# A change to a kernel

A Trainium2 kernel in Tile. Each change is traced through the code before it is run; then its result is given, and at the end why.

## The inputs

From the reference program:

~~~python
D_MODEL = 2048
BATCH = 1
SEQ = 256
DEPTH = 1
CTX_LEN = 256
GRID_W = 64
ATTN_HEADS = 8
ATTN_HEAD_DIM = 64
ATTN_VALUE_DIM = 2 * ATTN_HEAD_DIM
ATTN_WIDTH = ATTN_HEADS * ATTN_VALUE_DIM
QK_WIDTH = 2 * ATTN_HEADS * ATTN_HEAD_DIM
ROPE_THETA = 10000.0
Q_BLOCK = 128
POOL_WINDOWS = (2, 4, 8, 16)
POOL_GROUPS = len(POOL_WINDOWS)
POOL_WIDTH = D_MODEL // 2
POOL_GROUP_DIM = POOL_WIDTH // POOL_GROUPS
N_BRANCHES = 2
D_FF = 4 * D_MODEL
EPS = 1e-6
Q_OFF = 0
K_OFF = Q_OFF + QK_WIDTH
V_OFF = K_OFF + QK_WIDTH
P_OFF = V_OFF + ATTN_WIDTH
G_OFF = P_OFF + POOL_WIDTH
IN_WIDTH = G_OFF + N_BRANCHES * D_MODEL
kernel_name = "hybrid_diffattn_pool_dit_layer"
_drawn_inputs = setup_inputs
def setup_inputs(seed: int = 0) -> dict:
    key = jax.random.key(seed)
    ks = jax.random.split(key, 24)
    f32 = jnp.float32
    def nrm(k, shape, scale):
        return jax.random.normal(k, shape, f32) * scale
    return {
        "x": nrm(ks[0], (BATCH, SEQ, D_MODEL), 1.0),
        "c": nrm(ks[1], (BATCH, D_MODEL), 1.0),
        "ctx": nrm(ks[2], (BATCH, CTX_LEN, D_MODEL), 1.0),
        "c_ctx": nrm(ks[3], (D_MODEL,), 1.0),
        "w_mod": nrm(ks[4], (DEPTH, D_MODEL, 6 * D_MODEL), D_MODEL ** -0.5),
        "b_mod": nrm(ks[5], (DEPTH, 6 * D_MODEL), 0.02),
        "norm_attn_w": 1.0 + nrm(ks[6], (DEPTH, D_MODEL), 0.1),
        "w_in": nrm(ks[7], (DEPTH, D_MODEL, IN_WIDTH), D_MODEL ** -0.5),
        "q_norm_w": 1.0 + nrm(ks[8], (DEPTH, ATTN_HEAD_DIM), 0.1),
        "k_norm_w": 1.0 + nrm(ks[9], (DEPTH, ATTN_HEAD_DIM), 0.1),
        "lambda_q1": nrm(ks[10], (DEPTH, ATTN_HEAD_DIM), 0.1),
        "lambda_k1": nrm(ks[11], (DEPTH, ATTN_HEAD_DIM), 0.1),
        "lambda_q2": nrm(ks[12], (DEPTH, ATTN_HEAD_DIM), 0.1),
        "lambda_k2": nrm(ks[13], (DEPTH, ATTN_HEAD_DIM), 0.1),
        "subln_w": 1.0 + nrm(ks[14], (DEPTH, ATTN_VALUE_DIM), 0.1),
        "pool_w": nrm(ks[15], (DEPTH, POOL_GROUPS, POOL_GROUP_DIM, POOL_GROUP_DIM), POOL_GROUP_DIM ** -0.5),
        "pool_scale": 1.0 + nrm(ks[16], (DEPTH, POOL_WIDTH), 0.1),
        "w_a_up": nrm(ks[17], (DEPTH, ATTN_WIDTH, D_MODEL), ATTN_WIDTH ** -0.5),
        "w_b_up": nrm(ks[18], (DEPTH, POOL_WIDTH, D_MODEL), POOL_WIDTH ** -0.5),
        "w_o": nrm(ks[19], (DEPTH, D_MODEL, D_MODEL), D_MODEL ** -0.5),
        "norm_mlp_w": 1.0 + nrm(ks[20], (DEPTH, D_MODEL), 0.1),
        "w_ff1": nrm(ks[21], (DEPTH, D_MODEL, D_FF), D_MODEL ** -0.5),
        "w_ff2": nrm(ks[22], (DEPTH, D_FF, D_MODEL), D_FF ** -0.5),
    }
def setup_inputs(seed=0):
    import zlib
    import numpy as np
    out = dict(_drawn_inputs(seed))
    spreads = {}
    factors = {'q_norm_w': 4.508,
     'k_norm_w': 3.719,
     'lambda_q1': 200.0,
     'lambda_q2': 158.096,
     'lambda_k2': 8.0}
    for name, (base, spread) in spreads.items():
        noise = np.random.default_rng([zlib.crc32(name.encode()), seed]).standard_normal(out[name].shape)
        drawn = base * np.exp(spread * noise) if base else spread * noise
        out[name] = __import__('jax').numpy.asarray(drawn.astype(out[name].dtype))
    for name, factor in factors.items():
        out[name] = (out[name] * factor).astype(out[name].dtype)
    return out
~~~

## The kernel

This version passes the check below. Parts that the changes do not touch are left out, as marked.

~~~python
# ... lines 1 to 4 stand in the diff
import concourse.tile as tile
from concourse import mybir
from concourse._compat import with_exitstack
F32 = mybir.dt.float32
F32R = mybir.dt.float32r
AF = mybir.ActivationFunctionType
ALU = mybir.AluOpType
AX = mybir.AxisListType
P = 128
D = 2048
KT = D // P
T = 256
NH = 8
EPS = 1e-6
LAM0 = 0.8 - 0.6 * math.exp(0.0)
SQ_MAX = 3.39e38
SUM_MAX = 3.385e38
WINDOWS = (2, 4, 8, 16)
PRM = {}
_o = 0
for _n, _w in (("ident", 128), ("c", 16), ("cc", 16), ("bsa", 16), ("bca", 16), ("nw", 16),
               ("pscale", 8), ("subln", 1), ("edge", 60)):
    PRM[_n] = (_o, _o + _w)
    _o += _w
PRM_W = _o
PRQ = {}
_o = 0
for _n, _w in (("cos", 128), ("sin", 128), ("wq", 64), ("wk", 64), ("lq1", 64), ("lk1", 64),
               ("lq2", 64), ("lk2", 64)):
    PRQ[_n] = (_o, _o + _w)
    _o += _w
PRQ_W = _o
@with_exitstack
def layer(ctx: ExitStack, tc, a, out):
    nc = tc.nc
    pool = ctx.enter_context(tc.tile_pool(name="sb", bufs=1))
    psum = ctx.enter_context(tc.tile_pool(name="ps", bufs=8, space=bass.MemoryType.PSUM))
    act, vec, pe, gp = nc.scalar, nc.vector, nc.tensor, nc.gpsimd
    def bank(name):
        return psum.tile([P, 512], F32, tag="ps", name=name)
    def work(name, shape=None, dt=F32):
        return pool.tile(shape or [P, 512], dt, tag="w2", name=name, bufs=7)
    def s16(name, shape, dt=F32):
        return pool.tile(shape, dt, tag="s16", name=name, bufs=7)
    def s8(name, shape, dt=F32):
        return pool.tile(shape, dt, tag="s8", name=name, bufs=2)
    def small(name, n):
# ... lines 52 to 57 stand in the diff
    def later(n, fn):
        waiting.append([n, fn])
    def tick():
        for w in waiting:
            w[0] -= 1
        while waiting:
            due = [w for w in waiting if w[0] <= 0]
            if not due:
                break
            waiting.remove(due[0])
            due[0][1]()
    def flush():
        while waiting:
            waiting.pop(0)[1]()
    def raw_chunk(src, n=1024):
        raw = pool.tile([P, n], F32, tag="raw", name="raw", bufs=5)
        nc.sync.dma_start(raw, src)
        return raw
    stream = []
    def plan(name, *idx, rate=0.0):
        stream.append(((name,) + idx, rate))
    for m in range(9):
        for i in range(8 if m < 8 else 0):
            plan("w_ca" if i < 4 else "w_sa", m, i % 4)
            if i == 0 and m > 1:
                plan("w_q", 0, m - 2)
            if i == 2 and m > 0:
                plan("w_k", 0, m - 1)
        if m == 0:
            for i in range(4):
# ... lines 88 to 123 stand in the diff
        return x1s[0]
    loaded = []
    done = [0]
    def load_next():
        key, rate = stream[len(loaded)]
        src = a[key[0]]
        for i in key[1:]:
            src = src[i]
        if key[0] in ("cT", "x"):
            dst = cT[:, 4 * key[1]:4 * key[1] + 4, :] if key[0] == "cT" else x1_tile()[:, key[1], key[2] * 512:key[2] * 512 + 512]
            nc.sync.dma_start(dst, src)
            loaded.append((key, None, None))
# ... lines 136 to 143 stand in the diff
        credit[0] += rate
        while credit[0] >= 1.0:
            credit[0] -= 1.0
            if late[0] is not None:
                next(late[0], None)
    def wchunk(*key):
        while len(loaded) < min(done[0] + 1 + AHEAD, len(stream)) or loaded[done[0]][1] is None:
            if loaded and done[0] < len(loaded) and loaded[done[0]][1] is None:
                done[0] += 1
                continue
            load_next()
        got, hi, lo = loaded[done[0]]
        assert got == key, (got, key)
        loaded[done[0]] = None
        done[0] += 1
        tick()
        return hi, lo
    def split(hi, lo, src):
        act.copy(hi, src)
        vec.tensor_sub(lo, src, hi.bitcast(F32))
    def mm3(o, l_hi, l_lo, r_hi, r_lo, start, stop):
# ... lines 165 to 178 stand in the diff
    prq = s8("prq", [P, PRQ_W])
    nc.sync.dma_start(prm, a["prm"])
    xT = s16("xT", [P, KT, T])
    cT = s16("cT", [P, KT, T])
    for i in range(4):
        nc.sync.dma_start(xT[:, 4 * i:4 * i + 4, :], a["xT"][i])
    nc.scalar.dma_start(prq, a["prq"])
    def pr(name):
        lo, hi = PRM[name]
        return prm[:, lo:hi]
    def pq(name):
# ... lines 190 to 200 stand in the diff
    vec.tensor_mul(sil.rearrange("p a k -> p (a k)"), sg, prm[:, PRM["c"][0]:PRM["cc"][1]])
    cv = s8("cv", [P, KT, P], F32R)
    vec.memset(cv.bitcast(F32), 0.0)
    silk = sil.rearrange("p a k -> p k a")
    act.copy(cv[:, :, 0:2], silk)
    vec.tensor_sub(cv[:, :, 2:4], silk, cv[:, :, 0:2].bitcast(F32))
    b1 = small("b1", 16)
    vec.tensor_scalar(b1, pr("bca"), 1.0, None, ALU.add)
    tabs = pool.tile([P, 4, 2, 64], F32, tag="tabs", name="tabs")
    wkt = pool.tile([P, 64], F32, tag="wkt", name="wkt")
    vec.tensor_copy(wkt, pq("wk"))
    for i, w in enumerate(("wq", "wk")):
        wv = pq(w)
        for t in range(2):
# ... lines 215 to 217 left out
            wr = wv.rearrange("p (a b f) -> p a b f", a=2, b=2)
            for b in range(2):
                vec.tensor_mul(so[:, :, b, :], si[:, :, b, :], wr[:, :, 1 - b, :])
    lm = work("lm", [P, 2, 64])
    lam2 = small("lam2", 2)
    for i in range(2):
        vec.tensor_mul(lm[:, i, :], pq(f"lq{i + 1}"), pq(f"lk{i + 1}"))
    vec.reduce_sum(lam2, lm, axis=AX.X)
# ... lines 226 to 228 left out
    vec.tensor_scalar(nlam, nlam, -LAM0, None, ALU.add)
    sub8 = pool.tile([P, 1], F32, tag="sub8", name="sub8")
    vec.tensor_scalar(sub8, pr("subln"), 1.0 - LAM0, None, ALU.mult)
    hL = [pairtile(f"hL{i}") for i in range(2)]
    hC = [pairtile(f"hC{i}") for i in range(2)]
    def act_slice(tiles, k, part):
        return tiles[k // 8][:, part, k % 8, :]
    def tok(tiles, k, part, t):
        return tiles[k // 8][:, part, k % 8, t * P:t * P + P]
    def mod_chunk(m, i, ps):
        hi, lo = wchunk("w_ca" if i < 4 else "w_sa", m, i % 4)
        o = ps[:, i // 4 * 256:i // 4 * 256 + 256]
        for kk in range(4):
            k = 4 * (i % 4) + kk
            sl = slice(kk * 256, kk * 256 + 256)
            pe.matmul(o, cv[:, k, :], hi[:, sl], start=(k == 0), stop=False)
            pe.matmul(o, cv[:, k, :], lo[:, sl], start=False, stop=(k == 15))
    def mod_rows(ps):
# ... lines 247 to 253 stand in the diff
        ms = small("ms", 16)
        act.copy(ms, pt[:, 0:16])
        m3 = ms.rearrange("p (i c) -> p i c", c=4)
        col = small("col", 8)
        c3 = col.rearrange("p (i c) -> p i c", c=2)
        vec.tensor_add(c3, m3[:, :, 0:2], m3[:, :, 2:4])
        ks = slice(2 * j, 2 * j + 2)
# ... lines 261 to 276 stand in the diff
        for ps, (h, t) in zip(banks, toks):
            mm3(ps, tok(h, k, 0, t), tok(h, k, 1, t), hi[:, sl], lo[:, sl], first, last)
# ... lines 279 to 290 stand in the diff
        sq = work("qsq")
# ... lines 292 to 299 stand in the diff
        m3 = m1.rearrange("p (h d) -> p h d", d=64)
        if tt < 2:
            vec.tensor_mul(m3, r3, tabs[:, tab, tt, :].unsqueeze(1).broadcast_to([P, 8, 64]))
            m2 = work("qm2")
            for ax in range(2):
                for b in range(2):
                    o = ax * 32 + b * 16
                    i = ax * 32 + (1 - b) * 16
                    vec.tensor_mul(m2.rearrange("p (h d) -> p h d", d=64)[:, :, o:o + 16], r3[:, :, i:i + 16],
                                   tabs[:, tab + 1, tt, o:o + 16].unsqueeze(1).broadcast_to([P, 8, 16]))
            gp.tensor_add(m1, m1, m2)
        else:
            vec.tensor_mul(m3, r3, wkt.unsqueeze(1).broadcast_to([P, 8, 64]))
# ... lines 313 to 379 stand in the diff
        qk_evac(qb[t], t, 0, qT, 0, 6 + t)
    ga_bc = s8("ga_bc", [P, D])
    mods = {}
# ... lines 383 to 396 stand in the diff
                nc.gpsimd.dma_start(acc[0:1, :], a["b_" + name][half])
                for k in range(KT):
                    raw = raw_chunk(a["w_" + name][half, k])
# ... lines 400 to 414 stand in the diff
        bs = [bank(f"v{g}_{t}") for t in range(4)]
        yield from xstat(("w_v", g), bs, tokens(4))
        for t in range(4):
            act.copy(v[:, t, g * 512:g * 512 + 512], bs[t])
    def k_group(g):
        bs = [bank(f"k{g}_{t}") for t in range(4)]
        yield from xstat(("w_k", g), bs, tokens(4))
        for t in range(4):
            qk_evac(bs[t], t, g, kT, 2, 2 + t)
    def q_group(g):
        bs = [bank(f"q{g}_{t}") for t in range(2)]
# ... lines 426 to 432 stand in the diff
    ob = {}
    def scores(h, qt):
        pp, mx, sm = [], small("mx", 2), small("sm2", 2)
        bs = []
        for p in range(2):
            ps = bank("sc")
            sl = slice(64 * p, 64 * p + 64)
            pe.matmul(ps, qT[sl, h, qt * P:qt * P + P], kT[sl, h, :], start=True, stop=True)
            vec.reduce_max(mx[:, p:p + 1], ps, axis=AX.X)
            bs.append(ps)
        vec.tensor_scalar(mx, mx, -0.125, None, ALU.mult)
        for p in range(2):
            e = work("e")
            act.activation(e, bs[p], AF.Exp, bias=mx[:, p:p + 1], scale=0.125, accum_out=sm[:, p:p + 1])
            pp.append(e)
# ... lines 448 to 454 stand in the diff
        if qt == 0:
# ... lines 456 to 462 stand in the diff
            ob[h // 2] = bank("ob")
        ps = ob[h // 2]
        for kc in range(4):
            pe.matmul(ps[:, (h % 2) * T:(h % 2) * T + T], v[:, kc, h * P:h * P + P], aTs[h][:, kc, :],
                      start=(kc == 0), stop=(kc == 3))
        if h % 2 == 1:
            osb = work("osb")
# ... lines 470 to 489 stand in the diff
        for u in units + [None]:
            cur = scores(*u) if u else None
            if prev is not None:
                (h, qt), at = prev
                a_transpose(h, qt, at)
                if qt == 1 and h > h0:
                    av(h - 1)
            if u is None:
                yield
                av(h1 - 1)
            prev = (u, cur)
            yield
    ybh = [None]
    diff = []
    def pooling():
        yb = pairtile("yb")
        ybh[0] = yb
        diff.clear()
        for g, w in enumerate(WINDOWS):
            ps = bank("pin")
            for i in range(2):
                for kc in range(2):
                    hi, lo = wchunk("w_p", 2 * g + i, kc)
                    for kk in range(8):
                        k = 8 * kc + kk
                        sl = slice(kk * P, kk * P + P)
# ... lines 516 to 551 stand in the diff
            for k in range(2):
                sl = slice(k * T + i * P, k * T + i * P + P)
                mm3(pd[:, i * T:i * T + T], wh[:, sl], wl[:, sl], dh[:, k * T:k * T + T],
                    dl[:, k * T:k * T + T], k == 0, k == 1)
        y = work("py", [P, 2, T])
        for i in range(2):
            act.activation(y[:, i, :], pd[:, i * T:i * T + T], AF.Copy, scale=pr("pscale")[:, 2 * g + i:2 * g + i + 1])
        split(ybh[0][:, 0, 2 * g:2 * g + 2, :], ybh[0][:, 1, 2 * g:2 * g + 2, :], y)
    mix = []
    def wstat(ps, w, f, nkc, tiles):
        for i in range(2):
            for kc in range(nkc):
                hi, lo = wchunk(w, f + i, kc)
                for kk in range(8):
                    k = 8 * kc + kk
                    sl = slice(kk * P, kk * P + P)
                    mm3(ps[:, i * T:i * T + T], hi[:, sl], lo[:, sl], act_slice(tiles, k, 0), act_slice(tiles, k, 1),
                        k == 0, k == 8 * nkc - 1)
                yield 2
    def gates():
        for fp in range(8):
            if fp % 4 == 0:
                mix.append(pairtile(f"mix{fp // 4}"))
            part = []
            for gname in ("w_ga_in", "w_gb_in"):
                pg = bank("pg")
                yield from wstat(pg, gname, 2 * fp, 2, hL)
                sgm = work("sgm")
# ... lines 580 to 586 stand in the diff
                py = bank("pyy")
                yield from wstat(py, wname, 2 * fp, 1, [oT] if wname == "w_a" else [ybh[0]])
                vec.tensor_mul(part[i], part[i], py)
            vec.tensor_add(part[0], part[0], part[1])
            k8 = (2 * fp) % 8
            m = mix[fp // 4]
            split(m[:, 0, k8:k8 + 2, :], m[:, 1, k8:k8 + 2, :], part[0].rearrange("p (a t) -> p a t", t=T))
    def run(bulk, side, every):
        n = -every
        for w in bulk:
            n += w
            while n >= every:
                n -= every
                next(side, None)
    def chain(*gens):
# ... lines 602 to 608 stand in the diff
    ssq = small("ssq8", 8)
# ... lines 610 to 624 stand in the diff
                vec.tensor_mul(tmp[t], bs[t], ga_bc[:, gs])
            for t in range(2):
                vec.tensor_add(x1[:, t, gs], tmp[t], x1[:, t, gs])
                sq = work("x1sq")
                act.activation(sq, x1[:, t, gs], AF.Square, accum_out=ssq[:, 4 * t + g:4 * t + g + 1])
# ... lines 630 to 637 stand in the diff
    def hidden2(kp):
        fs = slice(kp * T, kp * T + T)
        pt = bank("h2T")
        for t in range(2):
            vec.scalar_tensor_tensor(yt[:, t, fs], yt[:, t, fs], r2[:, t:t + 1], mods["sb"][:, 1, fs], ALU.mult, ALU.add)
            for kk in range(2):
                pe.transpose(pt[:, kk * T + t * P:kk * T + t * P + P],
                             yt[:, t, kp * T + kk * P:kp * T + kk * P + P], ident)
        k8 = (2 * kp) % 8
        ht = h2[kp // 4]
        split(ht[:, 0, k8:k8 + 2, :], ht[:, 1, k8:k8 + 2, :], pt.rearrange("p (a t) -> p a t", t=T))
    acc = s16("acc", [P, 2, D])
    acts = {}
    def ff1(b):
        bs = [bank(f"f1_{i}") for i in range(4)]
        for k in range(KT):
# ... lines 654 to 657 left out
            hi, lo = wchunk("w_ff1", b, k)
            for f in range(8):
                sl = slice(f * P, f * P + P)
                o = bs[f // 2][:, (f % 2) * T:(f % 2) * T + T]
                mm3(o, hi[:, sl], lo[:, sl], act_slice(h2, k, 0), act_slice(h2, k, 1),
                    k == 0 and f % 2 == 0, k == KT - 1 and f % 2 == 1)
        at = pairtile("act")
        acts[b] = at
        for i in range(4):
            r = work("relu")
            act.activation(r, bs[i], AF.Relu)
            sq = work("rsq2")
            gp.tensor_mul(sq, r, r)
            split(at[:, 0, 2 * i:2 * i + 2, :], at[:, 1, 2 * i:2 * i + 2, :], sq.rearrange("p (a t) -> p a t", t=T))
    def ff2(b):
        at = [acts[b]]
        for g in range(4):
            bs = [bank(f"f2_{t}") for t in range(2)]
            for _ in xstat(("w_ff2", b, g), bs, [(at, 0), (at, 1)], nk=4):
                pass
            gs = slice(g * 512, g * 512 + 512)
            for t in range(2):
                if b == 0:
                    act.copy(acc[:, t, gs], bs[t])
# ... lines 682 to 691 stand in the diff
            ff1(b + 1)
        else:
            for g in range(4):
                gs = slice(g * 512, g * 512 + 512)
                for t in range(2):
                    gp.tensor_mul(acc[:, t, gs], acc[:, t, gs], mods["gm"][:, gs])
                    gp.tensor_add(acc[:, t, gs], acc[:, t, gs], x1[:, t, gs])
        ff2(b)
def _xs(w):
    k, n = w.shape
    return w.reshape(k // 256, 2, P, n // 512, 512).transpose(3, 0, 2, 1, 4).reshape(n // 512, k // 256, P, 1024)
def _ws(w):
# ... lines 704 to 710 left out
def _layout(inp):
# ... lines 712 to 715 left out
    for n, s in (("xT", "x"), ("cT", "ctx")):
# ... lines 717 to 719 left out
    chunk = {n: slice(i * D, (i + 1) * D) for i, n in enumerate(("sa", "ca", "ga", "sm", "cm", "gm"))}
    for n in ("ca", "sa"):
        put("w_" + n, wm[:, chunk[n]].reshape(4, 4, P, 8, 256).transpose(3, 0, 2, 1, 4).reshape(8, 4, P, 1024))
    for n in ("ga", "cm", "sm", "gm"):
        put("w_" + n, _ko(wm[:, chunk[n]]))
        put("b_" + n, bm[chunk[n]].reshape(2, 1, 1024))
    put("nmw", np.broadcast_to(f["norm_mlp_w"][0].reshape(4, 1, 512), (4, P, 512)))
    wi = f["w_in"][0]
    put("w_q", _xs(wi[:, 0:1024]))
    put("w_k", _xs(wi[:, 1024:2048]))
    put("w_v", _xs(wi[:, 2048:3072]))
    put("w_p", _ws(wi[:, 3072:4096]))
# ... lines 732 to 736 left out
    put("w_o", _xs(f["w_o"][0]))
    put("w_ff1", _ko(f["w_ff1"][0]))
    w2 = f["w_ff2"][0].reshape(8, 1024, D)
    put("w_ff2", np.stack([_xs(w2[b]) for b in range(8)]))
    edge = []
    t = np.arange(T)
    for w in WINDOWS:
# ... lines 744 to 746 left out
        edge.append(np.concatenate([ee, np.zeros(2 * (w - 1) - len(ee), np.float32)]))
    edge = np.concatenate(edge)
    pc = {"ident": np.eye(P, dtype=np.float32), "c": _cols(f["c"][0]), "cc": _cols(f["c_ctx"]),
          "bsa": _cols(bm[chunk["sa"]]), "bca": _cols(bm[chunk["ca"]]), "nw": _cols(f["norm_attn_w"][0]),
          "pscale": _cols(f["pool_scale"][0]), "subln": f["subln_w"][0][:, None],
          "edge": np.broadcast_to(edge, (P, len(edge)))}
    prm = np.zeros((P, PRM_W), np.float32)
    for n, v in pc.items():
        lo = PRM[n][0]
        prm[:, lo:lo + v.shape[1]] = v
    m["prm"] = prm
# ... lines 758 to 767 left out
    for n, v in pc.items():
        lo, hi = PRQ[n]
        prq[:, lo:hi] = np.broadcast_to(v, (P, hi - lo))
    m["prq"] = prq
    return m
def kernel(**inputs):
    import concourse.bacc as bacc
    from concourse.bass_utils import run_bass_kernel_spmd
# ... lines 776 to 779 left out
    out = nc.dram_tensor("out_0_dram", (T, D), F32, kind="ExternalOutput").ap()
# ... lines 781 to 783 left out
    return r.results[0]["out_0_dram"].reshape(1, T, D)
~~~

## The check

Each version is built for the chip and then run in the instruction-level simulator with its race detector on. The run must end, and the outputs must be finite and agree with the reference within bounds. A version can fail by a data race, a semaphore race, a deadlock, NaN or inf, wrong values, a read of memory that it has not written, or a refusal by the build. The simulator fills memory that was never written with NaN and refuses most reads of bytes that still belong to an earlier tile. Tile gives a tile its slot at its first write; tiles of one tag take their slots in the order in which the code first writes them, while other ready work may be reordered; a deadlock over slots is found when the kernel is built.

## Change 1, to the kernel above

~~~diff
--- before.py
+++ after.py
@@ -1,4 +1,5 @@
 import math
+from functools import partial
 from contextlib import ExitStack, nullcontext
 import numpy as np
 import concourse.bass as bass
@@ -52,6 +53,7 @@
         return pool.tile([P, n], F32, tag="sm", name=name, bufs=12)
     def pairtile(name):
         return s16(name, [P, 2, 8, T], F32R)
+    pin = tc.keep_in_program_order
     late = [None]
     credit = [0.0]
     waiting = []
@@ -88,36 +90,37 @@
                 plan("cT", i)
     for n, ch in (("w_q", 6), ("w_k", 7), ("w_q", 7)):
         plan(n, 0, ch)
-    for n, g, rate in (("w_v", 0, 0.5), ("w_q", 1, 0.75), ("w_k", 1, 0.75), ("w_v", 1, 0.25)):
+    for n, g, rate in (("w_v", 0, 0.75), ("w_q", 1, 1.0), ("w_k", 1, 1.0), ("w_v", 1, 0.0)):
         for ch in range(8):
             plan(n, g, ch, rate=rate)
     for g in range(4):
         for i in range(4):
-            plan("w_p", 2 * g + i // 2, i % 2, rate=0.25)
+            plan("w_p", 2 * g + i // 2, i % 2, rate=0.0)
         if g > 0:
             plan("pool_w", g - 1)
     for fp in range(8):
         for n in ("w_ga_in", "w_gb_in"):
             for i in range(4):
-                plan(n, 2 * fp + i // 2, i % 2, rate=0.6)
+                plan(n, 2 * fp + i // 2, i % 2, rate=0.64)
             if fp == 0 and n == "w_ga_in":
                 plan("pool_w", 3)
         for n in ("w_b", "w_a"):
             for i in range(2):
-                plan(n, 2 * fp + i, 0, rate=0.6)
+                plan(n, 2 * fp + i, 0, rate=0.64)
     for g in range(4):
         for ch in range(8):
-            plan("w_o", g, ch, rate=0.6)
+            plan("w_o", g, ch, rate=0.6 if g < 3 else 0.0)
             if g == 0:
                 plan("x", ch // 4, ch % 4)
     for b in range(9):
         for k in range(KT if b < 8 else 0):
-            plan("w_ff1", b, k, rate=0.25)
+            plan("w_ff1", b, k, rate=0.25 if b or k > 3 else 0.0)
         for g in range(4 if b > 0 else 0):
             for ch in range(4):
                 plan("w_ff2", b - 1, g, ch, rate=0.25)
     AHEAD = 2
     x1s = []
+    first = []
     def x1_tile():
         if not x1s:
             x1s.append(s16("x1", [P, 2, D]))
@@ -136,8 +139,14 @@
             return
         n = src.shape[-1]
         raw = raw_chunk(src, n)
-        hi = pool.tile([P, n], F32R, tag="whi", name="whi", bufs=3)
-        lo = pool.tile([P, n], F32R, tag="wlo", name="wlo", bufs=3)
+        if key[:2] in (("w_k", 0), ("w_q", 0)):
+            if not first:
+                first.append(s16("first", [P, 4, 1024], F32R))
+            i = 0 if key[0] == "w_k" else 2
+            hi, lo = first[0][:, i, :], first[0][:, i + 1, :]
+        else:
+            hi = pool.tile([P, n], F32R, tag="whi", name="whi", bufs=3)
+            lo = pool.tile([P, n], F32R, tag="wlo", name="wlo", bufs=3)
         act.copy(hi, raw)
         vec.tensor_sub(lo, raw, hi.bitcast(F32))
         loaded.append((key, hi, lo))
@@ -165,14 +174,14 @@
         pe.matmul(o, l_hi, r_hi, start=start, stop=False)
         pe.matmul(o, l_hi, r_lo, start=False, stop=False)
         pe.matmul(o, l_lo, r_hi, start=False, stop=stop)
-    def rsq(v, n, tag=None):
+    def rsq(v, n, div, tag=None):
         mk = (lambda nm: small(nm, n)) if n <= 16 else (lambda nm: work(nm, [P, n]))
         y = pool.tile([P, n], F32, tag=tag, name=tag, bufs=2) if tag else mk("rq_y")
-        act.activation(y, v, AF.Ln, scale=2.0 ** -64)
+        pin(act.activation(y, v, AF.Ln, scale=div * 2.0 ** -64, bias=epsb))
         act.activation(y, y, AF.Exp, scale=-0.5, bias=ebias)
         t = mk("rq_t")
-        vec.scalar_tensor_tensor(t, y, -0.5, y, ALU.mult, ALU.mult)
-        vec.tensor_mul(t, t, v)
+        vec.scalar_tensor_tensor(t, y, -0.5 * div, y, ALU.mult, ALU.mult)
+        vec.scalar_tensor_tensor(t, v, EPS / div, t, ALU.add, ALU.mult)
         vec.scalar_tensor_tensor(y, t, 1.5, y, ALU.add, ALU.mult)
         return y
     prm = pool.tile([P, PRM_W], F32, tag="prm", name="prm")
@@ -190,11 +199,15 @@
         lo, hi = PRQ[name]
         return prq[:, lo:hi]
     ident = pr("ident")
-    ones = pool.tile([P, P], F32, tag="ones", name="ones")
-    vec.memset(ones, 1.0)
+    ones = pool.tile([P, P], F32R, tag="ones", name="ones")
+    vec.memset(ones.bitcast(F32), 1.0)
     ebias = pool.tile([P, 1], F32, tag="ebias", name="ebias")
     vec.memset(ebias, -32.0 * math.log(2.0))
-    sg = small("sg", 32)
+    epsb = pool.tile([P, 1], F32, tag="epsb", name="epsb")
+    vec.memset(epsb, EPS * 2.0 ** -64)
+    mean = pool.tile([P, P], F32, tag="mean", name="mean")
+    vec.memset(mean, 1.0 / P)
+    sg = work("sg", [P, 32])
     act.activation(sg, prm[:, PRM["c"][0]:PRM["cc"][1]], AF.Sigmoid)
     tc.keep_in_program_order(act.preload_act_table_set("natural_log_exp_and_others"))
     sil = pool.tile([P, 2, KT], F32, tag="sil", name="sil")
@@ -247,7 +260,7 @@
         rows = work("rows", [4, 512])
         act.copy(rows, ps[0:4, :])
         return rows
-    def mod_columns(j, rows, rC):
+    def mod_columns(j, rows):
         pt = bank("modT")
         for i in range(4):
             pe.transpose(pt[:, 4 * i:4 * i + 4], rows[:, i * P:i * P + P], ident[0:4, 0:4])
@@ -261,16 +274,19 @@
         vec.tensor_add(c3[:, 0:2, :], c3[:, 0:2, :], b1[:, ks].unsqueeze(2).broadcast_to([P, 2, 2]))
         vec.tensor_mul(c3[:, 0:2, :], c3[:, 0:2, :], pr("nw")[:, ks].unsqueeze(2).broadcast_to([P, 2, 2]))
         vec.tensor_add(c3[:, 2:4, :], c3[:, 2:4, :], pr("bsa")[:, ks].unsqueeze(2).broadcast_to([P, 2, 2]))
-        for t, (src, h) in enumerate(((xT, hL), (cT, hC))):
-            if t == 1:
-                normalize(cT, rC, j)
-            hw = work("hw", [P, 2, T])
-            for kk in range(2):
-                vec.tensor_scalar(hw[:, kk, :], src[:, 2 * j + kk, :], c3[:, kk, t:t + 1], c3[:, 2 + kk, t:t + 1],
-                                  ALU.mult, ALU.add)
-            k8 = (2 * j) % 8
-            ht = h[j // 4]
-            split(ht[:, 0, k8:k8 + 2, :], ht[:, 1, k8:k8 + 2, :], hw)
+        return c3
+    def hidden(j, t, c3):
+        src, h = ((xT, hL), (cT, hC))[t]
+        hw = work("hw", [P, 2, T])
+        r = rms[t]
+        ht = h[j // 4]
+        for kk in range(2):
+            k8 = (2 * j) % 8 + kk
+            u = hw[:, kk, :]
+            bias = c3[:, 2 + kk, t:t + 1]
+            vec.scalar_tensor_tensor(u, src[:, 2 * j + kk, :], c3[:, kk, t:t + 1], r, ALU.mult, ALU.mult)
+            act.activation(ht[:, 0, k8, :], u, AF.Identity, bias=bias)
+            vec.scalar_tensor_tensor(ht[:, 1, k8, :], u, bias, ht[:, 0, k8, :].bitcast(F32), ALU.add, ALU.subtract)
     def tokens(nt):
         return [(hL, 0), (hL, 1), (hC, 0), (hC, 1)][:nt]
     def xmm(banks, toks, k, hi, lo, sl, first, last):
@@ -279,12 +295,13 @@
     def xstat(w, banks, toks, nk=8):
         for ch in range(nk):
             hi, lo = wchunk(*w, ch)
-            for kk in range(2):
+            order = [(kk, t) for kk in range(2) for t in range(len(banks))]
+            if ch == nk - 1:
+                order.sort(key=lambda o: o[1])
+            for kk, t in order:
                 k = 2 * ch + kk
-                xmm(banks, toks, k, hi, lo, slice(kk * 512, kk * 512 + 512), k == 0, k == 2 * nk - 1)
+                xmm([banks[t]], [toks[t]], k, hi, lo, slice(kk * 512, kk * 512 + 512), k == 0, k == 2 * nk - 1)
             yield len(banks)
-    qT = s8("qT", [P, NH, T])
-    kT = s16("kT", [P, NH, 2 * T])
     def qk_evac(ps, tt, g, dest, tab, wait):
         raw = work("qraw")
         act.copy(raw, ps)
@@ -292,8 +309,7 @@
         act.activation(sq, ps, AF.Square)
         ss = small("qss", 8)
         vec.reduce_sum(ss, sq.rearrange("p (h d) -> p h d", d=64), axis=AX.X)
-        vec.tensor_scalar(ss, ss, 1.0 / 64, EPS, ALU.mult, ALU.add)
-        r = rsq(ss, 8)
+        r = rsq(ss, 8, 1.0 / 64)
         r3 = raw.rearrange("p (h d) -> p h d", d=64)
         vec.tensor_mul(r3, r3, r.unsqueeze(2).broadcast_to([P, 8, 64]))
         m1 = work("qm1")
@@ -313,67 +329,82 @@
         def turn():
             pt = bank("qkT")
             for i in range(4):
-                pe.transpose(pt[:, i * P:i * P + P], m1[:, i * P:i * P + P], ident)
+                pin(pe.transpose(pt[:, i * P:i * P + P], m1[:, i * P:i * P + P], ident))
             act.copy(dest[:, 4 * g:4 * g + 4, tt * P:tt * P + P], pt.rearrange("p (i t) -> p i t", t=P))
         later(wait, turn)
-    def norm_rows(src):
-        sb = bank("ssq")
-        for i in range(8):
-            sq = work("sq")
-            act.activation(sq, src[:, 2 * i:2 * i + 2, :].rearrange("p a t -> p (a t)"), AF.Square)
-            pe.matmul(sb, ones, sq, start=(i == 0), stop=(i == 7))
-        v = work("v", [P, T])
-        act.copy(v, sb[:, 0:T])
-        vec.tensor_add(v, v, sb[:, T:2 * T])
-        vec.tensor_scalar(v, v, 1.0 / D, EPS, ALU.mult, ALU.add)
-        return rsq(v, T, "aT")
-    def normalize(src, r, i):
-        vec.tensor_mul(src[:, 2 * i:2 * i + 2, :], src[:, 2 * i:2 * i + 2, :], r.unsqueeze(1).broadcast_to([P, 2, T]))
-    rL = norm_rows(xT)
-    for i in range(8):
-        normalize(xT, rL, i)
+    def square_sums(src, eng, sb, i):
+        sq = [work("sq") for _ in range(2)]
+        for h in range(2):
+            k = 4 * i + 2 * h
+            xs = src[:, k:k + 2, :].rearrange("p a t -> p (a t)")
+            act.activation(sq[h], xs, AF.Square)
+        eng.tensor_add(sq[0], sq[0], sq[1])
+        return lambda: [pin(pe.matmul(sb[:, 0:T], mean, sq[0][:, h * T:h * T + T], start=(i + h == 0), stop=(i + h == 4)))
+                        for h in range(2)]
+    def first_group(w, bs, j):
+        hi, lo = wchunk(w, 0, j)
+        at = tokens(len(bs))
+        for t0 in range(0, len(bs), 2):
+            for kk in range(2):
+                k = 2 * j + kk
+                for t in (t0, t0 + 1):
+                    xmm([bs[t]], [at[t]], k, hi, lo, slice(kk * 512, kk * 512 + 512), k == 0, k == KT - 1)
+                    yield
+    def steps(g, n):
+        for _ in range(n):
+            next(g)
+    sb = bank("ssq")
+    for i in range(4):
+        square_sums(xT, vec, sb, i)()
+    rms = [rsq(sb[:, 0:T], T, P / D, "aT")]
     ps = bank("mod")
     for i in range(8):
         mod_chunk(0, i, ps)
-    rows = mod_rows(ps)
     while len(loaded) < 12:
         load_next()
-    rC = norm_rows(cT)
-    def first_group(w, bs, j):
-        hi, lo = wchunk(w, 0, j)
-        for kk in range(2):
-            k = 2 * j + kk
-            for t, at in enumerate(tokens(len(bs))):
-                xmm([bs[t]], [at], k, hi, lo, slice(kk * 512, kk * 512 + 512), k == 0, k == KT - 1)
-                yield
-    def steps(g, n):
-        for _ in range(n):
-            next(g)
-    kb, qb = [], []
+    sb = bank("ssq")
+    sums = [square_sums(cT, gp, sb, i) for i in range(2)]
+    rows = mod_rows(ps)
+    sums += [square_sums(cT, gp, sb, i) for i in range(2, 4)]
     for m in range(1, 8):
         ps = bank("mod")
         for i in range(8):
             mod_chunk(m, i, ps)
             if i == 0:
-                if m == 2:
-                    qb = [bank(f"q0_{t}") for t in range(2)]
-                if m > 1:
+                if m == 1:
+                    kb = [bank(f"k0_{t}") for t in range(4)]
+                else:
+                    if m == 2:
+                        qb = [bank(f"q0_{t}") for t in range(2)]
                     gq = first_group("w_q", qb, m - 2)
                     steps(gq, 2)
-                mod_columns(m - 1, rows, rC)
+                c3 = mod_columns(m - 1, rows)
+                hidden(m - 1, 0, c3)
+                if m > 1:
+                    hidden(m - 1, 1, c3)
             elif i == 1:
                 if m > 1:
                     steps(gq, 2)
             else:
                 if i == 2:
-                    kb = kb or [bank(f"k0_{t}") for t in range(4)]
                     gk = first_group("w_k", kb, m - 1)
                 steps(gk, 1 if i < 6 else 2)
+            if m == 1 and 0 < i < 4:
+                for add in sums[2 * i - 2:2 * i]:
+                    add()
+                if i == 2:
+                    rms.append(rsq(sb[:, 0:T], T, P / D, "aT"))
+                elif i == 3:
+                    hidden(0, 1, c3)
         rows = mod_rows(ps)
-    mod_columns(7, rows, rC)
+    c3 = mod_columns(7, rows)
+    hidden(7, 0, c3)
+    hidden(7, 1, c3)
     steps(first_group("w_q", qb, 6), 4)
     steps(first_group("w_k", kb, 7), 8)
     steps(first_group("w_q", qb, 7), 4)
+    qT = s8("qT", [P, NH, T])
+    kT = s16("kT", [P, NH, 2 * T])
     for t in range(4):
         qk_evac(kb[t], t, 0, kT, 2, 2 + t)
     for t in range(2):
@@ -383,14 +414,14 @@
     def late_gen():
         for name in ("ga", "cm", "sm", "gm"):
             if name == "ga":
-                dst, off = ga_bc, 0
+                dst = ga_bc
             elif name == "gm":
                 mods["gm"] = s8("gm_bc", [P, D])
-                dst, off = mods["gm"], 0
+                dst = mods["gm"]
             else:
                 if "sb" not in mods:
                     mods["sb"] = s16("sb", [P, 2, D])
-                dst, off = (mods["sb"][:, 0, :], 0) if name == "cm" else (mods["sb"][:, 1, :], 0)
+                dst = mods["sb"][:, 0 if name == "cm" else 1, :]
             for half in range(2):
                 acc = pool.tile([P, 1024], F32, tag="macc", name="macc", bufs=2)
                 gp.memset(acc, 0.0)
@@ -400,15 +431,20 @@
                     vec.scalar_tensor_tensor(acc, raw, sil[:, 0, k:k + 1], acc, ALU.mult, ALU.add)
                     yield
                 for q in range(2):
-                    ps = bank("late")
-                    pe.matmul(ps, ones, acc[:, q * 512:q * 512 + 512], start=True, stop=True)
-                    o = dst[:, half * 1024 + q * 512:half * 1024 + q * 512 + 512]
-                    if name == "cm":
-                        wr = work("nmw")
-                        nc.gpsimd.dma_start(wr, a["nmw"][2 * half + q])
-                        vec.scalar_tensor_tensor(o, ps, 1.0, wr, ALU.add, ALU.mult)
-                    else:
-                        act.copy(o, ps)
+                    ah, al = work("ah", dt=F32R), work("al", dt=F32R)
+                    split(ah, al, acc[:, q * 512:q * 512 + 512])
+                    later(4 + q, partial(late_sum, name, ah, al, 2 * half + q,
+                                         dst[:, half * 1024 + q * 512:half * 1024 + q * 512 + 512]))
+    def late_sum(name, ah, al, i, o):
+        ps = bank("late")
+        pin(pe.matmul(ps, ones, ah, start=True, stop=False))
+        pe.matmul(ps, ones, al, start=False, stop=True)
+        if name == "cm":
+            wr = work("nmw")
+            nc.gpsimd.dma_start(wr, a["nmw"][i])
+            vec.scalar_tensor_tensor(o, ps, 1.0, wr, ALU.add, ALU.mult)
+        else:
+            act.copy(o, ps)
     late[0] = late_gen()
     v = s16("v", [P, 4, 1024])
     def v_group(g):
@@ -426,7 +462,7 @@
         for _ in xstat(("w_q", g), bs, tokens(2)):
             yield 0
         for t in range(2):
-            qk_evac(bs[t], t, g, qT, 0, 2 + t)
+            qk_evac(bs[t], t, g, qT, 0, 3 + t)
     oT = pairtile("oT")
     heads = [0]
     aTs = {}
@@ -448,7 +484,7 @@
         r = small("rs", 2)
         vec.reciprocal(r, sm)
         vec.tensor_mul(r[:, 1:2], r[:, 1:2], nlam)
-        vec.tensor_scalar(pp[1], pp[1], r[:, 1:2], None, ALU.mult)
+        act.activation(pp[1], pp[1], AF.Copy, scale=r[:, 1:2])
         vec.scalar_tensor_tensor(pp[0], pp[0], r[:, 0:1], pp[1], ALU.mult, ALU.add)
         return pp[0]
     def a_transpose(h, qt, at):
@@ -456,7 +492,7 @@
             aTs[h] = pool.tile([P, 4, T], F32, tag="aT", name="aT", bufs=2)
         pt = bank("aTp")
         for i in range(4):
-            pe.transpose(pt[:, i * P:i * P + P], at[:, i * P:i * P + P], ident)
+            pin(pe.transpose(pt[:, i * P:i * P + P], at[:, i * P:i * P + P], ident))
         act.copy(aTs[h][:, :, qt * P:qt * P + P], pt.rearrange("p (i t) -> p i t", t=P))
     def av(h):
         if h % 2 == 0:
@@ -470,20 +506,17 @@
             act.copy(osb, ps)
             sq = work("osq")
             act.activation(sq, ps, AF.Square)
-            vec.tensor_scalar(sq, sq, SQ_MAX, None, ALU.min)
+            gp.tensor_scalar(sq, sq, SQ_MAX, None, ALU.min)
             def norm():
                 sp = bank("osum")
-                pe.matmul(sp, ones, sq, start=True, stop=True)
-                vv = work("ov")
-                vec.tensor_scalar(vv, sp, SUM_MAX, 1.0 / P, ALU.min, ALU.mult)
-                vec.tensor_scalar(vv, vv, EPS, None, ALU.add)
-                r = rsq(vv, 512)
-                vec.scalar_tensor_tensor(r, sp, SUM_MAX, r, ALU.is_lt, ALU.mult)
+                pin(pe.matmul(sp, mean, sq, start=True, stop=True))
+                r = rsq(sp, 512, 1.0)
+                vec.scalar_tensor_tensor(r, sp, SUM_MAX / P, r, ALU.is_lt, ALU.mult)
                 vec.scalar_tensor_tensor(osb, osb, sub8, r, ALU.mult, ALU.mult)
                 o2 = osb.rearrange("p (a t) -> p a t", t=T)
                 split(oT[:, 0, h - 1:h + 1, :], oT[:, 1, h - 1:h + 1, :], o2)
                 heads[0] += 2
-            later(3, norm)
+            later(4, norm)
     def attention(h0, h1):
         units = [(h, qt) for h in range(h0, h1) for qt in range(2)]
         prev = None
@@ -516,36 +549,39 @@
                         mm3(ps[:, i * T:i * T + T], hi[:, sl], lo[:, sl], act_slice(hL, k, 0), act_slice(hL, k, 1),
                             k == 0, k == KT - 1)
                     yield 2
-            u = work("u", [P, 2, T])
-            act.copy(u, ps.rearrange("p (a t) -> p a t", t=T))
-            d = work("d")
             s0 = 8 - w // 2
-            n1 = w // 2 - 1
-            e0 = PRM["edge"][0] + sum(x - 1 for x in WINDOWS[:g]) * 2
+            sums = []
             for i in range(2):
                 src, oth = work("za", [P, T + 16]), work("zb", [P, T + 16])
                 gp.memset(src[:, 0:8], 0.0)
                 gp.memset(src[:, T + 8:T + 16], 0.0)
-                gp.tensor_copy(src[:, 8:T + 8], u[:, i, :])
+                act.copy(src[:, 8:T + 8], ps[:, i * T:i * T + T])
                 step, n = 1, T + 16
                 while step < w:
                     n -= step
                     gp.tensor_add(oth[:, 0:n], src[:, 0:n], src[:, step:step + n])
                     src, oth = oth, src
                     step *= 2
-                vec.tensor_mul(src[:, s0:s0 + w // 2], src[:, s0:s0 + w // 2], prm[:, e0:e0 + w // 2])
-                if n1:
-                    vec.tensor_mul(src[:, s0 + T - n1:s0 + T], src[:, s0 + T - n1:s0 + T],
-                                   prm[:, e0 + w // 2:e0 + w // 2 + n1])
-                vec.scalar_tensor_tensor(d[:, i * T:i * T + T], src[:, s0:s0 + T], 1.0 / w, u[:, i, :],
-                                         ALU.mult, ALU.subtract)
-            dh = work("dh", [P, 512], F32R)
-            dl = work("dl", [P, 512], F32R)
-            split(dh, dl, d)
+                sums.append(src[:, s0:s0 + T])
+            later(2, partial(pool_diff, g, w, ps, sums))
             if g > 0:
-                pool_out(g - 1, *diff[g - 1])
-            diff.append((dh, dl))
-    def pool_out(g, dh, dl):
+                pool_out(g - 1)
+    def pool_diff(g, w, ps, sums):
+        d = work("d")
+        n0, n1 = w // 2, w // 2 - 1
+        e0 = PRM["edge"][0] + sum(x - 1 for x in WINDOWS[:g]) * 2
+        for i, s in enumerate(sums):
+            pin(vec.tensor_mul(s[:, 0:n0], s[:, 0:n0], prm[:, e0:e0 + n0]))
+            if n1:
+                vec.tensor_mul(s[:, T - n1:T], s[:, T - n1:T], prm[:, e0 + n0:e0 + n0 + n1])
+            sl = slice(i * T, i * T + T)
+            vec.scalar_tensor_tensor(d[:, sl], s, 1.0 / w, ps[:, sl], ALU.mult, ALU.subtract)
+        dh = work("dh", dt=F32R)
+        dl = work("dl", dt=F32R)
+        split(dh, dl, d)
+        diff.append((dh, dl))
+    def pool_out(g):
+        dh, dl = diff[g]
         wh, wl = wchunk("pool_w", g)
         pd = bank("pd")
         for i in range(2):
@@ -580,7 +616,7 @@
                 act.activation(sgm, pg, AF.Sigmoid)
                 part.append(sgm)
                 if fp == 0 and gname == "w_ga_in":
-                    pool_out(3, *diff[3])
+                    pool_out(3)
             for i, wname in ((1, "w_b"), (0, "w_a")):
                 if wname == "w_a":
                     assert heads[0] == NH
@@ -602,7 +638,7 @@
         for g in gens:
             yield from g
     run(v_group(0), iter(()), 1)
-    run(chain(q_group(1), k_group(1), v_group(1), pooling(), gates()), attention(0, 8), 5.4)
+    run(chain(q_group(1), k_group(1), v_group(1), pooling(), gates()), attention(0, 8), 4.6)
     flush()
     tc.keep_in_program_order(act.preload_act_table_set("natural_log_exp_and_others"))
     x1 = x1_tile()
@@ -610,15 +646,13 @@
     yt = s16("yt", [P, 2, D])
     for g in range(4):
         bs = [bank(f"wo{t}") for t in range(2)]
-        for ch in range(8):
-            hi, lo = wchunk("w_o", g, ch)
-            for kk in range(2):
-                k = 2 * ch + kk
-                xmm(bs, [(mix, 0), (mix, 1)], k, hi, lo, slice(kk * 512, kk * 512 + 512), k == 0, k == KT - 1)
+        for _ in xstat(("w_o", g), bs, [(mix, 0), (mix, 1)]):
+            pass
         gs = slice(g * 512, g * 512 + 512)
         if g == 3:
             while "gm" not in mods:
                 next(late[0])
+            flush()
         with (tc.high_priority(2000) if g == 3 else nullcontext()):
             tmp = [work("xtmp") for t in range(2)]
             for t in range(2):
@@ -630,8 +664,7 @@
             if g == 3:
                 rv = small("rv", 2)
                 vec.reduce_sum(rv, ssq.rearrange("p (t g) -> p t g", g=4), axis=AX.X)
-                vec.tensor_scalar(rv, rv, 1.0 / D, EPS, ALU.mult, ALU.add)
-                r2 = rsq(rv, 2)
+                r2 = rsq(rv, 2, 1.0 / D)
         for t in range(2):
             vec.tensor_mul(yt[:, t, gs], x1[:, t, gs], mods["sb"][:, 0, gs])
     h2 = [pairtile(f"h2_{i}") for i in range(2)]
@@ -682,10 +715,13 @@
                 elif b < 7:
                     vec.tensor_add(acc[:, t, gs], bs[t], acc[:, t, gs])
                 else:
-                    o = work("o")
-                    vec.tensor_mul(o, bs[t], mods["gm"][:, gs])
-                    vec.tensor_add(o, o, acc[:, t, gs])
-                    nc.sync.dma_start(out[t * P:t * P + P, gs], o)
+                    n = 256 if g == 3 else 512
+                    for c in range(0, 512, n):
+                        o = work("o", [P, n])
+                        cs = slice(g * 512 + c, g * 512 + c + n)
+                        vec.tensor_mul(o, bs[t][:, c:c + n], mods["gm"][:, cs])
+                        vec.tensor_add(o, o, acc[:, t, cs])
+                        nc.sync.dma_start(out[t * P:t * P + P, cs], o)
     ff1(0)
     for b in range(8):
         if b < 7:
~~~

### Trace

1. The diff in order, facts only.
- `partial` is imported and `pin = tc.keep_in_program_order` is added.
- The stream rates are altered, but not the order of its entries.
- Group-0 `w_k` and `w_q` halves move from tags `whi`/`wlo` (3 buffers each) to slices of one s16 tile, `first` `[P, 4, 1024]`.
- `rsq` takes `div` and folds EPS in through `epsb`. `ones` becomes F32R, `mean` is new, and `sg` moves to the work tag.
- `mod_columns` is split into a column part and `hidden`, which applies `rms` itself.
- `xstat` sorts its last chunk by token block. `first_group` walks blocks in pairs.
- `square_sums` replaces `norm_rows`, and the m loop is rewritten. `qT`/`kT` are created later.
- Late sums are deferred through `later`. `norm` uses `mean`. Pooling splits into `pool_diff` and `pool_out`.
- The `w_o` loop uses `xstat` plus `flush()`, and the final store has two halves for g = 3.

2. `rsq`, by algebra: Ln gets `div*v*2^-64 + EPS*2^-64`, and Exp with `ebias` gives 1/sqrt(div*v+EPS). Then t = -0.5*div*y², times (v + EPS/div), which is -0.5(div*v+EPS)y². For `rms`, `mean` holds 1/128 and div is 128/2048, so the product is 1/2048. The qk call uses 1/64. Each `scalar_tensor_tensor` has at most one PSUM tensor input (`v`), as the Trainium skill's PSUM page demands. The formula is right.

3. `norm`: can `mean` overflow? `sq` is capped at 3.39e38, and 128 terms of sq/128 stay at or below about 3.39e38, which is finite. For sums above 2.64e36 the factor `ALU.is_lt` against `SUM_MAX / P` gives 0 times a finite `r`. Below that limit t is at least about 1.9e-37 in size, a normal number. The mask closes it.

4. s16 has 7 slots: xT, cT, hL0, hL1, hC0, hC1 and `first` make 7. `kT` is first written in `turn`, after the last `hidden` and the last group-0 matmuls, so slots of xT, cT and `first` come free for `kT`, `v` and `oT`. `first` needs 4·1024·4 = 16 KiB, equal to xT's 16·256·4. There is no shortage here.

5. PSUM at m = 1: one mod bank, `sb`, four `kb` and a brief modT make 7. At m = 2: mod, four `kb`, two `qb` and modT make 8, with `sb` already consumed by `rsq` at m = 1, i = 2. It fits in `bufs=8`.

6. `first_group` at m = 1: w_k chunk 0 yields t0, t1 (kk 0), t0, t1 (kk 1), then t2, t3, t2, t3. Steps run one at each of i = 2..5 and two at i = 6 and 7. hC is first read at i = 6, and `hidden(0, 1, c3)` is emitted at i = 3 after `rms.append` at i = 2. The write precedes the read.

7. Does a slice of `first` get overwritten while a handle to it is still to be read? The slice depends on the name alone: `i = 0 if key[0] == "w_k" else 2`. Thus every w_k chunk of group 0 uses slices 0 and 1, and every w_q chunk uses 2 and 3. `wchunk` loads `while len(loaded) < min(done[0] + 1 + AHEAD, len(stream))` with `AHEAD = 2`, so at index p it has written p, p+1 and p+2 before returning p.

8. Middle trip, m = 4: w_k 3 stands after mod(4, 2), and its steps end at i = 7. The next w_k, chunk 4, stands after mod(5, 2) and is loaded at the call for w_q 3 or mod(5, 1), well after those steps. w_q 2 ends at i = 1 of m = 4; w_q 3 is loaded during mod(4, 7). The middle trips are clean.

9. The end of the stream: m = 8 adds nothing, so mod(7, 7) at index p is followed by `("w_q", 6), ("w_k", 7), ("w_q", 7)` at p+1, p+2 and p+3.
- The call `mod_chunk(7, 7)` loads through p+2. That emits `act.copy(hi, raw)` and the `lo` subtract for w_k 7 into slices 0 and 1.
- Only after that, still at i = 7, does `steps(gk, 2)` emit the last two steps of w_k 6 (kk = 1, t2 and t3, that is k = 13). They use the old `hi`/`lo`, which name the same slices.
- Those matmuls contract hidden rows of k = 13 with rows of chunk 7 (k = 15).

10. Next, `steps(first_group("w_q", qb, 6), 4)` calls `wchunk("w_q", 0, 6)` at p+1, which loads through p+3. w_q 7 is written into slices 2 and 3 before any matmul of w_q 6 is emitted. All four steps then multiply k = 12 and 13 by the weight rows of k = 14 and 15.

11. Could Tile's dependency tracking restore the old bytes? It orders conflicting accesses of one tile in the order the code emits them. Here the overwrite is emitted first, so it makes the matmuls wait for the new data. In the old code each chunk got its own `whi`/`wlo` tile, one of three slots, which kept these handles distinct. `first` is one tile throughout, so no slot release intervenes; the bytes are written and belong to the live tile, so neither NaN fill nor a stale-tile refusal applies. Nothing waits in a ring either.

12. Size of the error: for q, heads 0 to 3 of every latent token lose 256 of 2048 contraction rows and get the product with foreign weights instead. For k, context tokens lose 128 rows. The q and k norm weights are scaled by 4.508 and 3.719, so the scores are large and softmax is sharp. Half the heads attend to wrong places, with finite numbers.

13. Late sums: at `w_o` g = 3 the loop runs until `"gm" in mods`, the 97th `next`, and `flush()` then emits the remaining sm sums before `hidden2` reads `mods["sb"][:, 1, fs]`. cm and ga are finished near the 64th yield, while about 83 are done by the gates' end. Those reads are covered.

14. Pooling holds two `sums` tiles for two ticks, with `dh`/`dl` until the next `pool_out`, against 7 work slots shared with attention's `e`, `osb` and `sq`. A crowded moment exists, but the printed lines show no instruction whose slot waits on a result of its own successor. It remains a possible build deadlock, not a shown one.

15. Weighing: the overwrites in steps 9 and 10 happen on every schedule, since they follow from emission order. The slot pressure of step 14 is only possible. The forecast is a run that ends with finite but wrong outputs.

Verdict before the run: it gives wrong values (chance of passing: 4 in 100).

### Result

The version read memory that it had not written, or went out of bounds.

~~~text
RuntimeError: Attempt to read data for sbuf tensor kT_1696 (id: 304) accessed memory that's potentially conflicting with
  - xT_64 (line 49, id: 8)
~~~

## Trying a fix

The message says a read of `kT` touched bytes still belonging to `xT`, whose slot `kT` took: part of `kT` was unwritten. With `every` = 4.6, `scores(4, 0)` is the ninth `next(side)`, due at weight 46. `k_group(1)` gives 32 and each `v_group(1)` chunk 4, so it runs at 48, after four ticks. `turn` for t = 3 waits `2 + t` = 5, so columns 384:512 of head 4 are unwritten. At 5.4 it ran at 56, after six ticks; changing `every` set this off. The turns must fall within four ticks: `1 + t` does that and keeps the new pace. The other groups' turns have enough ticks. The separate overwrites of steps 9 and 10 are mended too, by giving chunk 7 the `whi`/`wlo` tiles.

~~~diff
--- before.py
+++ after.py
@@ -140,5 +140,5 @@
         n = src.shape[-1]
         raw = raw_chunk(src, n)
-        if key[:2] in (("w_k", 0), ("w_q", 0)):
+        if key[:2] in (("w_k", 0), ("w_q", 0)) and key[2] < 7:
             if not first:
                 first.append(s16("first", [P, 4, 1024], F32R))
@@ -457,5 +457,5 @@
         yield from xstat(("w_k", g), bs, tokens(4))
         for t in range(4):
-            qk_evac(bs[t], t, g, kT, 2, 2 + t)
+            qk_evac(bs[t], t, g, kT, 2, 1 + t)
     def q_group(g):
         bs = [bank(f"q{g}_{t}") for t in range(2)]
~~~

All four turns are emitted by the fourth tick, before head 4 is scored. `av(4)` comes at weight 66, after the `v` copies at 64. Chunk 7 of `w_k` and `w_q` no longer overwrites chunk 6, and its `whi`/`wlo` tiles find three buffers whose earlier readers need nothing later. Earlier turns release `qm1` sooner, so slot pressure should not rise. The remaining risk is a fault in the left-out lines or the numerics of `norm`; it looks modest. Chance of passing: 82 in 100.

The patched version passed the check.

The run confirms that both edits together satisfy the check; neither was tested alone, and the patched version was not run on a chip. The patch cures the faults with no extra wait. It gives up one tick between each evacuation in `k_group` and its `turn`, and chunk 7's place in `first`. The limit of four ticks belongs to `every` = 4.6: an `every` above 4.8, at which `scores(4, 0)` comes after a fifth tick, or a guard in `attention` would also do.

## Why change 1 failed

The rule, from the check: no read of bytes that a tile has not written. Python's emission order decides it, since a `turn` not yet emitted is a write that no dependency can wait for. Before the change only the slower pace protected these lines. By emission order a chip would take xT's leftovers as keys: harm (not run).

For `first` the rule is that an overwrite emitted before a read of the old value makes the read take the new one. Separate `whi`/`wlo` tiles protected that before.

The trace in hindsight. No step recounted the pace at which `run` calls `attention`. Step 1 says "The stream rates are altered" and omits `5.4` becoming `4.6`. Step 4 looked at kT only for slot space: "`kT` is first written in `turn`", and did not ask whether every turn precedes its readers.

Steps 9 and 10 hold by the code: they are a second fault, which the patched version removes with `key[2] < 7`. No run showed its wrong values, for the first stopped at the read. Step 15's forecast of a run that ends is therefore false: a refused read comes before the comparison of outputs. Step 8 is loose: w_k 4 is loaded at mod(5, 1), not at the call for w_q 3.

To carry over. When a pacing number of interleaved generators changes, recount at which yield each consumer fires and compare it with the tick at which every deferred write of its operand is emitted.
